# A change to a kernel

A Trainium2 kernel in Tile. Each change is traced through the code before it is run; then its result is given, and at the end why.

## The inputs

From the reference program:

~~~python
D_MODEL = 1024
BATCH = 1
SEQ = 2048
DEPTH = 1
CHUNK = 64
MIX_WIDTH = D_MODEL
POOL_WIDTH = MIX_WIDTH // 2
POOL_WINDOWS = (2, 4, 8, 16)
POOL_GROUPS = len(POOL_WINDOWS)
POOL_GROUP_DIM = POOL_WIDTH // POOL_GROUPS
DN_WIDTH = MIX_WIDTH - POOL_WIDTH
DN_HEADS = 4
DN_HEAD_DIM = DN_WIDTH // DN_HEADS
CONV_K = 4
IN_COLS = POOL_WIDTH + 4 * DN_WIDTH + 2 * DN_HEADS
MEM_LEN = 256
XA_HEADS = 4
XA_HEAD_DIM = D_MODEL // XA_HEADS
D_FF = 4 * D_MODEL
EPS = 1e-6
kernel_name = "hymba_pool_gdn_memxattn_layer"
_drawn_inputs = setup_inputs
def setup_inputs(seed: int = 0) -> dict:
    key = jax.random.key(seed)
    ks = jax.random.split(key, 24)
    def nrm(k, shape, scale):
        return jax.random.normal(k, shape, jnp.float32) * scale
    def gain(k, shape):
        return 1.0 + 0.05 * jax.random.normal(k, shape, jnp.float32)
    L = DEPTH
    return {
        "x": nrm(ks[0], (BATCH, SEQ, D_MODEL), 1.0),
        "mem": nrm(ks[1], (BATCH, MEM_LEN, D_MODEL), 1.0),
        "norm_mix_g": gain(ks[2], (L, D_MODEL)),
        "w_in": nrm(ks[3], (L, D_MODEL, IN_COLS), D_MODEL ** -0.5),
        "w_pool": nrm(ks[4], (L, POOL_GROUPS, POOL_GROUP_DIM, POOL_GROUP_DIM), POOL_GROUP_DIM ** -0.5),
        "pool_scale": gain(ks[5], (L, POOL_WIDTH)),
        "conv_w": nrm(ks[6], (L, CONV_K, 3 * DN_WIDTH), CONV_K ** -0.5),
        "a_log": jnp.log(jax.random.uniform(ks[7], (L, DN_HEADS), jnp.float32, 1.0, 16.0)),
        "dt_bias": 0.5 + 0.1 * jax.random.normal(ks[8], (L, DN_HEADS), jnp.float32),
        "dn_out_norm_g": gain(ks[9], (L, DN_HEAD_DIM)),
        "w_out": nrm(ks[10], (L, MIX_WIDTH, D_MODEL), MIX_WIDTH ** -0.5),
        "norm_xattn_g": gain(ks[11], (L, D_MODEL)),
        "mem_norm_g": gain(ks[12], (L, D_MODEL)),
        "w_xq": nrm(ks[13], (L, D_MODEL, D_MODEL), D_MODEL ** -0.5),
        "w_xk": nrm(ks[14], (L, D_MODEL, D_MODEL), D_MODEL ** -0.5),
        "w_xv": nrm(ks[15], (L, D_MODEL, D_MODEL), D_MODEL ** -0.5),
        "w_xo": nrm(ks[16], (L, D_MODEL, D_MODEL), D_MODEL ** -0.5),
        "norm_mlp_g": gain(ks[17], (L, D_MODEL)),
        "w_up": nrm(ks[18], (L, D_MODEL, D_FF), D_MODEL ** -0.5),
        "w_down": nrm(ks[19], (L, D_FF, D_MODEL), D_FF ** -0.5),
        "final_norm_g": gain(ks[20], (D_MODEL,)),
    }
def setup_inputs(seed=0):
    import zlib
    import numpy as np
    out = dict(_drawn_inputs(seed))
    spreads = {}
    factors = {'dt_bias': 8.0,
     'dn_out_norm_g': 3.243,
     'norm_xattn_g': 8.0,
     'mem_norm_g': 8.0,
     'norm_mlp_g': 6.526}
    for name, (base, spread) in spreads.items():
        noise = np.random.default_rng([zlib.crc32(name.encode()), seed]).standard_normal(out[name].shape)
        drawn = base * np.exp(spread * noise) if base else spread * noise
        out[name] = __import__('jax').numpy.asarray(drawn.astype(out[name].dtype))
    for name, factor in factors.items():
        out[name] = (out[name] * factor).astype(out[name].dtype)
    return out
~~~

## The kernel

This version passes the check below. Parts that the changes do not touch are left out, as marked.

~~~python
from contextlib import ExitStack
import concourse.bass as bass
import concourse.tile as tile
from concourse import bass_utils, mybir
from concourse.masks import make_identity
from concourse._compat import with_exitstack
F32 = mybir.dt.float32
F32R = mybir.dt.float32r
BF16 = mybir.dt.bfloat16
AF = mybir.ActivationFunctionType
ALU = mybir.AluOpType
P = 128
S = 2048
D = 1024
DFF = 4096
MEM = 256
H = 4
TB = 512
NB = S // TB
NT = TB // P
KC = D // P
EPS = 1e-6
WINDOWS = (2, 4, 8, 16)
C_U, C_Q, C_K, C_V, C_Z = 0, 512, 1024, 1536, 2048
SW = 1056
G1, K1, K2, Q1, V1, HN, VO, TS, ND, PD = 3, 3, 2, 4, 5, (17, 17, 17, 16), 4, 0, 3, 1
@with_exitstack
def hymba_layer(ctx: ExitStack, tc: tile.TileContext, x, mem, norm_mix_g, w_in, w_pool, pool_scale, conv_w,
# ... lines 29 to 34 left out
    const = ctx.enter_context(tc.tile_pool(name="const", bufs=1))
    wp = ctx.enter_context(tc.tile_pool(name="wp", bufs=3))
    sm = ctx.enter_context(tc.tile_pool(name="sm", bufs=2))
    dram = ctx.enter_context(tc.tile_pool(name="dram", bufs=1, space=bass.MemoryType.DRAM))
    ps_acc = ctx.enter_context(tc.tile_pool(name="ps_acc", bufs=4, space=bass.MemoryType.PSUM))
    ps_tr = ctx.enter_context(tc.tile_pool(name="ps_tr", bufs=2, space=bass.MemoryType.PSUM))
    ps_dl = ctx.enter_context(tc.tile_pool(name="ps_dl", bufs=2, space=bass.MemoryType.PSUM))
    yT_d = [dram.tile([D, TB], F32, tag=f"yT_d{i}", name=f"yT_d{i}") for i in range(NB)]
    wop_d = dram.tile([TB, D], F32, tag="wop_d", name="wop_d")
    wqk_d = dram.tile([D, D], F32, tag="wqk_d", name="wqk_d")
    vwo_d = dram.tile([D, D], F32, tag="vwo_d", name="vwo_d")
    kTm_d = dram.tile([D, MEM], F32, tag="kTm_d", name="kTm_d")
    vTm_d = dram.tile([D, MEM], F32, tag="vTm_d", name="vTm_d")
    h_d = [dram.tile([TB, D], F32, tag=f"h_d{i}", name=f"h_d{i}") for i in range(NB)]
    n3_d = [dram.tile([D, TB], F32, tag=f"n3_d{i}", name=f"n3_d{i}") for i in range(NB)]
    nT_d = [dram.tile([4, 2, P, 1024], F32, tag=f"nT_d{i}", name=f"nT_d{i}") for i in range(NB // 2)]
    wdT_d = [dram.tile([4, 2, P, 1024], F32, tag=f"wdT_d{i}", name=f"wdT_d{i}") for i in range(DFF // D)]
    def acc_tile(nm):
        return ps_acc.tile([P, 512], F32, tag="acc", name=nm)
    def tr_tile(nm):
        return ps_tr.tile([P, 512], F32, tag="tr", name=nm)
    def dl_tile(nm):
        return ps_dl.tile([P, 512], F32, tag="dl", name=nm)
    ident = const.tile([P, P], F32, tag="ident", name="ident")
    make_identity(nc, ident)
    ones = const.tile([P, P], F32, tag="ones", name="ones")
    nc.vector.memset(ones, 1.0)
    mhalf = const.tile([P, 16], F32, tag="mhalf", name="mhalf")
    nc.vector.memset(mhalf, -0.5)
    def wsplit(src, a, n, nm):
        raw = wp.tile([P, SW], F32, tag="w32", name=f"ws_{nm}")[:, :a * n]
        nc.sync.dma_start(raw.rearrange("p (a n) -> p a n", a=a), src)
        hi = wp.tile([P, SW], F32R, tag="whi", name=f"wh_{nm}")[:, :a * n]
        lo = wp.tile([P, SW], F32R, tag="wlo", name=f"wl_{nm}")[:, :a * n]
        split_ps(hi, lo, raw)
        return hi.rearrange("p (a n) -> p a n", a=a), lo.rearrange("p (a n) -> p a n", a=a)
    def split_ps(hi, lo, ps, gain=None):
        if gain is None:
            nc.scalar.copy(hi, ps)
            nc.vector.tensor_tensor(lo, ps, hi.bitcast(F32), ALU.subtract)
        else:
            nc.scalar.activation(hi, ps, AF.Copy, scale=gain)
            nc.vector.scalar_tensor_tensor(lo, ps, gain, hi.bitcast(F32), ALU.mult, ALU.subtract)
    def mm3(ps, lh, ll, rh, rl, first, last):
        nc.tensor.matmul(ps, lhsT=lh, rhs=rh, start=first, stop=False)
        nc.tensor.matmul(ps, lhsT=lh, rhs=rl, start=False, stop=False)
        nc.tensor.matmul(ps, lhsT=ll, rhs=rh, start=False, stop=last)
    def powmh(dst, src, add):
        nc.scalar.activation(dst, src, AF.Copy, bias=add)
        nc.gpsimd.tensor_tensor(dst, dst, mhalf[:, :dst.shape[-1]], ALU.pow)
    def rms_scale(dst, src, nm):
        ss = sm.tile([P, 1], F32, tag="ss", name=f"ss_{nm}", bufs=4)
        nc.scalar.activation(dst, src, AF.Square, scale=1.0 / 32, accum_out=ss)
        rs = sm.tile([P, 1], F32, tag="rs", name=f"rs_{nm}", bufs=4)
        powmh(rs, ss, EPS)
        return rs
    w_in_v = w_in.rearrange("(k p) c -> p k c", p=P)
    hctx = ctx.enter_context(ExitStack())
    hp = hctx.enter_context(tc.tile_pool(name="hp", bufs=8, side="right"))
    rctx = ctx.enter_context(ExitStack())
    xp = rctx.enter_context(tc.tile_pool(name="xp", bufs=4, side="right"))
    cvp = rctx.enter_context(tc.tile_pool(name="cvp", bufs=2, side="right"))
    with ExitStack() as actx:
        dp = actx.enter_context(tc.tile_pool(name="dp", bufs=1))
        d2 = actx.enter_context(tc.tile_pool(name="d2", bufs=2))
        def transposed_operand(src_tiles, ntok, gain, nm):
            res = []
            per = 512 // ntok
            for d0 in range(0, KC, per):
                hi = hp.tile([P, 512], F32R, tag="hhi", name=f"hhi_{nm}_{d0}")
                lo = hp.tile([P, 512], F32R, tag="hlo", name=f"hlo_{nm}_{d0}")
                for dd in range(per):
# ... lines 107 to 112 left out
                    res.append((hi[:, sl], lo[:, sl]))
            return res
        threads = []
        def step():
            for th in list(threads):
                try:
                    next(th)
                except StopIteration:
                    threads.remove(th)
        def dense(gen):
            for _ in gen:
                step()
        def hold(n):
            for _ in range(n):
                yield
        class Blk:
            pass
        def x_load(b):
            bk = Blk()
            bk.xts = []
            for t in range(NT):
                xt = xp.tile([P, D], F32, tag="xt", name=f"xt_{b}_{t}")
                nc.sync.dma_start(xt, x[b * TB + t * P:b * TB + (t + 1) * P, :])
                jk = d2.tile([P, D], BF16, tag="jk", name=f"jk_{b}_{t}", bufs=1)
                rs = rms_scale(jk, xt, f"x{b}_{t}")
                nc.vector.tensor_scalar_mul(xt, xt, rs)
                bk.xts.append(xt)
            return bk
        gst = dp.tile([P, P], F32, tag="wpT", name="gst", bufs=2)[:KC, :]
        nc.scalar.dma_start(gst, norm_mix_g.rearrange("o (k p) -> (o k) p", p=P))
# ... lines 143 to 145 left out
        g_mix = const.tile([P, KC], F32, tag="g_mix", name="g_mix")
        nc.vector.tensor_copy(g_mix, gps[:, :KC])
        ws0 = [wsplit(w_in_v[:, 4 * i:4 * i + 4, C_Z + 256:C_Z + 520], 4, 264, f"in0_{C_Z + 256}_{i}") for i in range(2)]
        inc4 = dp.tile([P, H, P], F32, tag="inc4", name="inc4")
# ... lines 150 to 152 left out
        gt = dp.tile([P, P], F32, tag="gt", name="gt")
# ... lines 154 to 156 left out
        gtr = dp.tile([P, P], F32R, tag="gtr", name="gtr")
        nc.gpsimd.tensor_copy(gtr, gt)
        offm = dp.tile([P, P], F32, tag="offm", name="offm")
# ... lines 160 to 162 left out
        invc = dp.tile([P, 16], F32, tag="invc", name="invc")
        for j in range(16):
            nc.vector.memset(invc[:, j:j + 1], 1.0 / (j + 1))
        Sst = dp.tile([P, H, P], F32, tag="Sst", name="Sst")
        Dm = dp.tile([P, 16, P], F32, tag="Dm", name="Dm")
        nc.vector.memset(Dm, 0.0)
        halo = dp.tile([P, 12, 3], F32, tag="halo", name="halo")
        nc.vector.memset(halo, 0.0)
        uhalo = dp.tile([P, 4, 15], F32, tag="uhalo", name="uhalo")
        nc.vector.memset(uhalo, 0.0)
        VR = 77
        vec = const.tile([P, VR], F32, tag="vec", name="vec")
# ... lines 175 to 177 left out
        dtb = const.tile([P, H], F32, tag="dtb", name="dtb")
        nega = const.tile([P, H], F32, tag="nega", name="nega")
        def load_consts():
            vst = dp.tile([P, P], F32, tag="wpl", name="vst", bufs=2)[:VR, :]
# ... lines 182 to 220 left out
        def gates(b, bk):
# ... lines 222 to 224 left out
            ab = sm.tile([P, NT, 8], F32, tag="ab", name=f"ab_{b}")
            nc.vector.scalar_tensor_tensor(ab, ba, -1.0, ba, ALU.mult, ALU.max)
            nc.scalar.activation(ab, ab, AF.Exp, scale=-1.0)
            mnb = sm.tile([P, NT, H], F32, tag="mnb", name=f"mnb_{b}")
            nc.vector.tensor_scalar_min(mnb, bb, 0.0)
            nc.scalar.activation(mnb, mnb, AF.Exp)
            den = sm.tile([P, NT, H], F32, tag="den", name=f"den_{b}")
            nc.vector.tensor_scalar_add(den, ab[:, :, 0:4], 1.0)
            nc.vector.reciprocal(den, den)
            beta = sm.tile([P, NT, H], F32, tag="beta", name=f"beta_{b}")
            nc.vector.tensor_tensor(beta, mnb, den, ALU.mult)
            nc.scalar.activation(ab, ab, AF.Ln, bias=1.0)
            gg = sm.tile([P, NT, H], F32, tag="gg", name=f"gg_{b}")
            nc.vector.scalar_tensor_tensor(gg, aa, 0.0, ab[:, :, 4:8], ALU.max, ALU.add)
            nc.vector.tensor_tensor(gg, gg, nega.unsqueeze(1).broadcast_to([P, NT, H]), ALU.mult)
            lnb = sm.tile([P, NT, H], F32, tag="lnb", name=f"lnb_{b}")
            nc.vector.scalar_tensor_tensor(lnb, bb, 0.0, ab[:, :, 0:4], ALU.min, ALU.subtract)
            bk.at = at = [dp.tile([P, H, P], F32, tag=f"at{t}", name=f"at{t}_{b}") for t in range(NT)]
            gs = [sm.tile([P, NT, H], F32R, tag=f"gs{i}", name=f"gs{i}_{b}", bufs=1) for i in range(2)]
            nc.scalar.copy(gs[0], gg)
            nc.vector.tensor_tensor(gs[1], gg, gs[0].bitcast(F32), ALU.subtract)
            def masked(t):
                res = []
                for i, tag in enumerate(("gm", "hx")):
                    m_ = d2.tile([P, H, P], F32R, tag=tag, name=f"gm{i}_{b}_{t}")
                    nc.gpsimd.tensor_tensor(m_, inc4, gs[i].bitcast(F32)[:, t, :].unsqueeze(2).broadcast_to([P, H, P]),
                                            ALU.mult)
                    res.append(m_)
                return res
            ms_ = [masked(0), masked(1)]
            yield from hold(G1)
# ... lines 256 to 260 left out
            dec = sm.tile([P, 3, NT, H], F32, tag="dec", name=f"dec_{b}")
            nc.scalar.activation(dec.rearrange("p a t h -> p (a t h)"), pg[:, :48], AF.Exp)
            bk.gam, tail, bk.tot = dec[:, 0], dec[:, 1], dec[:, 2]
            bk.ngam = sm.tile([P, NT, H], F32, tag="ngam", name=f"ngam_{b}")
            nc.vector.tensor_scalar_mul(bk.ngam, bk.gam, -1.0)
            bk.kds = sm.tile([P, NT, H], F32, tag="kds", name=f"kds_{b}")
# ... lines 267 to 279 left out
        def conv_silu(b, ps, ch, dst):
            raw = cvp.tile([P, 527], F32, tag="raw", name=f"raw_{b}_{ch}")
            nc.gpsimd.tensor_copy(raw[:, 0:3], halo[:, ch, :])
            nc.scalar.copy(raw[:, 3:515], ps)
            if b < NB - 1:
                nc.gpsimd.tensor_copy(halo[:, ch, :], raw[:, 512:515])
            ac = cvp.tile([P, 527], F32, tag="cac", name=f"cac_{b}_{ch}")
            a5 = ac[:, :512]
            nc.vector.tensor_scalar_mul(a5, raw[:, 0:512], g_cv[:, 0, ch:ch + 1])
            for j in range(1, 4):
                nc.vector.scalar_tensor_tensor(a5, raw[:, j:j + 512], g_cv[:, j, ch:ch + 1], a5, ALU.mult, ALU.add)
            nc.scalar.activation(dst, a5, AF.Silu)
        def tok_major(src, nm):
            pt = tr_tile(nm)
            for t in range(NT):
                nc.tensor.transpose(pt[:, t * P:(t + 1) * P], src[:, t * P:(t + 1) * P], ident)
            return pt
        def sumsq(pt, nm):
            ss = sm.tile([P, NT], F32, tag="sq4", name=f"sq4_{nm}", bufs=6)
            for t in range(NT):
                jk = d2.tile([P, P], BF16, tag="jq", name=f"jq_{nm}_{t}")
                nc.scalar.activation(jk, pt[:, t * P:(t + 1) * P], AF.Square, accum_out=ss[:, t:t + 1])
            return ss
        def k_head(b, bk, h, ps):
            sT = cvp.tile([P, 527], F32, tag="sT", name=f"sTk_{b}_{h}")
# ... lines 305 to 308 left out
            rk = sm.tile([P, NT], F32, tag="rk", name=f"rk_{b}_{h}", bufs=4)
# ... lines 310 to 322 left out
        def q_head(b, bk, h, ps):
            conv_silu(b, ps, h, bk.qT[:, h, :])
            yield from hold(Q1)
            pt = tok_major(bk.qT[:, h, :], f"ptq_{b}_{h}")
            ss = sumsq(pt, f"q{b}_{h}")
            nc.gpsimd.tensor_scalar(bk.sq[:, :, h], ss, float(P), float(P) * EPS, ALU.mult, ALU.add)
            bk.nq += 1
        def v_head(b, bk, h, ps):
            sT = cvp.tile([P, 527], F32, tag="sT", name=f"sTv_{b}_{h}")
            conv_silu(b, ps, 8 + h, sT[:, :512])
            yield from hold(V1)
            pt = tok_major(sT, f"ptv_{b}_{h}")
            nc.scalar.copy(bk.vv[:, h], pt.rearrange("p (t c) -> p t c", t=NT))
            bk.nv += 1
        def inverse(b, bk):
# ... lines 338 to 340 left out
            UT = bk.UT = dp.tile([P, 16, P], F32, tag="UT", name=f"UT_{b}")
# ... lines 342 to 348 left out
            ub = dp.tile([64, 32, 32], F32, tag="ub", name=f"ub_{b}")
            dU = dram.tile([4, 16, 32, 32], F32, tag="dU", name=f"dU_{b}", bufs=2)
# ... lines 351 to 354 left out
            xb = dp.tile([64, 32, 32], F32, tag="xb", name=f"xb_{b}")
            nc.gpsimd.memset(xb, 0.0)
            nc.gpsimd.memset(xb.rearrange("p r c -> p (r c)")[:, 0:1024:33], 1.0)
            tb = dp.tile([64, 256], F32, tag="tb", name=f"tb_{b}")
# ... lines 359 to 365 left out
            dX = dram.tile([4, 16, 32, 32], F32, tag="dX", name=f"dX_{b}", bufs=2)
# ... lines 367 to 373 left out
        def horner(b, bk, ts):
            UT = bk.UT
            for t in ts:
# ... lines 377 to 380 left out
                dT = d2.tile([P, H, P], F32, tag="gm", name=f"dT_{b}_{t}")
# ... lines 382 to 387 left out
                vT = d2.tile([P, H, P], F32, tag="vT", name=f"vT_{b}_{t}")
# ... lines 389 to 391 left out
                for it in range(3):
# ... lines 393 to 397 left out
                    if it < 2:
                        nx = d2.tile([P, H, P], F32, tag="hx", name=f"hx_{b}_{t}_{it}")
# ... lines 400 to 405 left out
        def qk(b, bk):
            while bk.nq < H or bk.nk < H or not hasattr(bk, "UT"):
                yield
            nc.gpsimd.tensor_tensor(bk.sq, bk.sq, mhalf.rearrange("p (t h) -> p t h", t=NT), ALU.pow)
            for t in range(NT):
                pq = dl_tile(f"pq_{b}_{t}")
                for h in range(H):
                    nc.tensor.matmul(pq[:, h * P:(h + 1) * P], lhsT=bk.kT[:, h, t * P:(t + 1) * P],
                                     rhs=bk.qT[:, h, t * P:(t + 1) * P], start=True, stop=True)
                nc.vector.tensor_tensor(bk.at[t], pq.rearrange("p (h c) -> p h c", h=H), bk.at[t], ALU.mult)
                yield
            bk.qk = True
        def chain(b, bk):
# ... lines 419 to 421 left out
            for t in range(NT):
# ... lines 423 to 426 left out
                if not fst:
# ... lines 428 to 438 left out
                    oq = d2.tile([P, H, P], F32, tag="oq", name=f"oq_{b}_{t}", bufs=1)
# ... lines 440 to 446 left out
                wv = d2.tile([P, H, P], F32, tag="wv", name=f"wv_{b}_{t}")
# ... lines 448 to 471 left out
        def y_tile(b, bk, t):
            vv, sq, zt = bk.vv, bk.sq, bk.zt
            ov = vv[:, :, t, :]
            ms = sm.tile([P, H], F32, tag="ms", name=f"ms_{b}_{t}", bufs=4)
            for h in range(H):
                jk = d2.tile([P, P], BF16, tag="jq", name=f"jo_{b}_{t}_{h}")
                nc.scalar.activation(jk, vv[:, h, t, :], AF.Square, accum_out=ms[:, h:h + 1])
            s2 = sm.tile([P, H], F32, tag="s2", name=f"s2_{b}_{t}", bufs=4)
# ... lines 480 to 493 left out
            yst = d2.tile([P, H, P], F32, tag="wv", name=f"yst_{b}_{t}")
            nc.scalar.activation(yst, py.rearrange("p (h c) -> p h c", h=H), AF.Copy, scale=g_dn)
            nc.scalar.dma_start(yT_d[b][TB:D, t * P:(t + 1) * P].rearrange("(h p) s -> p h s", p=P), yst)
        def pool_group(b, g, ps):
            w = WINDOWS[g]
            raw = cvp.tile([P, 527], F32, tag="raw", name=f"rawu_{b}_{g}")
# ... lines 500 to 504 left out
            while sh < w:
                nxt = cvp.tile([P, 527], F32, tag="cac" if sh in (1, 4) else "sT", name=f"pl_{b}_{g}_{sh}")
                off += sh
                nc.gpsimd.tensor_tensor(nxt[:, off:527], cur[:, off:527], cur[:, off - sh:527 - sh], ALU.add)
                cur, sh = nxt, sh * 2
            po = cvp.tile([P, 527], F32, tag="cac", name=f"po_{b}_{g}")
            nc.vector.scalar_tensor_tensor(po[:, 0:512], cur[:, 15:527], 1.0 / w, raw[:, 15:527],
# ... lines 512 to 517 left out
        def ht(nm):
            hcnt[0] ^= 1
            return hp.tile([P, 512], F32, tag="hhi" if hcnt[0] else "hlo", name=nm)
        def w_pool_out():
            def transposed(g):
                wpl = dp.tile([P, P], F32, tag="wpl", name=f"wpl_{g}", bufs=2)
                nc.sync.dma_start(wpl, w_pool[g])
                pwt = tr_tile(f"pwt_{g}")
                nc.tensor.transpose(pwt[:, :P], wpl, ident)
                wpT = dp.tile([P, P], F32, tag="wpT", name=f"wpT_{g}", bufs=2)
                nc.scalar.activation(wpT, pwt[:, :P], AF.Copy, scale=g_psc[:, g:g + 1])
                return wpT
            nxt = transposed(0)
            yield
            for g in range(4):
                wpT = nxt
                if g < 3:
                    nxt = transposed(g + 1)
                for hf in range(2):
                    wo = ht(f"wo_{g}_{hf}")
                    nc.sync.dma_start(wo, w_out[g * P:(g + 1) * P, hf * 512:(hf + 1) * 512])
                    wn = ht(f"wn_{g}_{hf}")
                    pw = acc_tile(f"pw_{g}_{hf}")
                    nc.tensor.matmul(pw, lhsT=wpT, rhs=wo, start=True, stop=True)
                    nc.scalar.copy(wn, pw)
                    nc.scalar.dma_start(wop_d[g * P:(g + 1) * P, hf * 512:(hf + 1) * 512], wn)
                yield
        def mem_proj(wsrc, dst, nm):
            mts = []
            for t in range(2):
                ss = sm.tile([P, 2], F32, tag="ss2", name=f"ss2_{nm}_{t}")
                halves = []
                for i in range(2):
                    mt = ht(f"mt_{nm}_{t}_{i}")
                    nc.sync.dma_start(mt, mem[t * P:(t + 1) * P, i * 512:(i + 1) * 512])
                    jk = d2.tile([P, 512], BF16, tag="jk", name=f"jkm_{nm}_{t}_{i}", bufs=1)
                    nc.scalar.activation(jk, mt, AF.Square, scale=1.0 / 32, accum_out=ss[:, i:i + 1])
                    halves.append(mt)
                rs = sm.tile([P, 1], F32, tag="rs", name=f"rsm_{nm}_{t}", bufs=4)
# ... lines 557 to 563 left out
            for d0 in range(0, KC, 2):
                hi = hp.tile([P, 512], F32R, tag="hhi", name=f"mhi_{nm}_{d0}")
                lo = hp.tile([P, 512], F32R, tag="hlo", name=f"mlo_{nm}_{d0}")
# ... lines 567 to 590 left out
        def mem_load(src, nm):
            sv = src.rearrange("(k p) m -> p k m", p=P)
            res = []
            for i in range(4):
                raw = ht(f"{nm}st_{i}")
                nc.sync.dma_start(raw.rearrange("p (k m) -> p k m", k=2), sv[:, 2 * i:2 * i + 2, :])
                hi = hp.tile([P, 512], F32R, tag="hhi", name=f"{nm}hi_{i}")
                lo = hp.tile([P, 512], F32R, tag="hlo", name=f"{nm}lo_{i}")
                split_ps(hi, lo, raw)
                res += [(hi[:, c * MEM:(c + 1) * MEM], lo[:, c * MEM:(c + 1) * MEM]) for c in range(2)]
            return res
        def mem_qk():
            kTm = mem_load(kTm_d, "lk")
            wq_v = w_xq.rearrange("(k p) c -> p k c", p=P)
            wqk_v = wqk_d.rearrange("(k p) c -> p k c", p=P)
            def prep(h):
                qs = []
                for i in range(4):
                    q_ = ht(f"wq_{h}_{i}").rearrange("p (k e) -> p k e", k=2)
                    nc.sync.dma_start(q_, wq_v[:, 2 * i:2 * i + 2, h * 256:(h + 1) * 256])
                    qs.append(q_)
                wqT = []
                for e in range(2):
                    hi = wp.tile([P, SW], F32R, tag="whi", name=f"wqh_{h}_{e}")
                    lo = wp.tile([P, SW], F32R, tag="wlo", name=f"wql_{h}_{e}")
                    for i in range(2):
                        pt = tr_tile(f"pwq_{h}_{e}_{i}")
                        for k in range(4):
                            nc.tensor.transpose(pt[:, k * P:(k + 1) * P],
                                                qs[2 * i + k // 2][:, k % 2, e * P:(e + 1) * P], ident)
                        split_ps(hi[:, i * 512:(i + 1) * 512], lo[:, i * 512:(i + 1) * 512], pt)
                    wqT.append((hi, lo))
                return wqT
            for h in range(H):
                wqT = prep(h)
                yield
                for k in range(KC):
                    ps = acc_tile(f"pqk_{h}_{k}")
                    for e in range(2):
                        kh, kl = kTm[2 * h + e]
                        mm3(ps[:, :MEM], wqT[e][0][:, k * P:(k + 1) * P], wqT[e][1][:, k * P:(k + 1) * P],
                            kh, kl, e == 0, e == 1)
                    if k % 2 == 0:
                        og = ht(f"og_{h}_{k}").rearrange("p (k m) -> p k m", k=2)
                    nc.scalar.copy(og[:, k % 2, :], ps[:, :MEM])
                    if k % 2 == 1:
                        nc.scalar.dma_start(wqk_v[:, k - 1:k + 1, h * MEM:(h + 1) * MEM], og)
                    if k % 4 == 3:
                        yield
        def mem_vo():
            vTm = mem_load(vTm_d, "lv")
            for h in range(H):
                ws = [wsplit(w_xo[(2 * h + e) * P:(2 * h + e + 1) * P, :].unsqueeze(1), 1, D, f"xo_{h}_{e}")
                      for e in range(2)]
                for mc in range(2):
                    for hf in range(2):
                        og = ht(f"ov_{h}_{mc}_{hf}")
                        ps = acc_tile(f"pvo_{h}_{mc}_{hf}")
                        for e in range(2):
                            vh, vl = vTm[2 * h + e]
                            mm3(ps, vh[:, mc * P:(mc + 1) * P], vl[:, mc * P:(mc + 1) * P],
                                ws[e][0][:, 0, hf * 512:(hf + 1) * 512], ws[e][1][:, 0, hf * 512:(hf + 1) * 512],
                                e == 0, e == 1)
                        nc.scalar.copy(og, ps)
                        nc.scalar.dma_start(vwo_d[(2 * h + mc) * P:(2 * h + mc + 1) * P, hf * 512:(hf + 1) * 512], og)
                    yield
        for b in range(NB):
            bk = nxt_blk
            bk.nk = bk.nq = bk.nv = bk.nz = 0
            bk.T = set()
            bk.hn = transposed_operand(bk.xts, TB, g_mix, f"x{b}")
            if b == 0:
                load_consts()
            bk.zt = [dp.tile([P, H, P], F32, tag=f"zt{t}", name=f"zt{t}_{b}") for t in range(NT)]
            bk.ba = sm.tile([P, NT, 8], F32, tag="ba", name=f"ba_{b}")
            def z2_done(t, ps, bk=bk):
                nc.scalar.activation(bk.zt[t][:, 2:4, :], ps[:, 0:256].rearrange("p (h c) -> p h c", c=P), AF.Silu)
                nc.vector.tensor_copy(bk.ba[:, t, :], ps[:, 256:264])
            def z1_done(t, ps, bk=bk):
                nc.scalar.activation(bk.zt[t][:, 0:2, :], ps[:, 0:256].rearrange("p (h c) -> p h c", c=P), AF.Silu)
                bk.nz += 1
            dense(proj_tm(b, bk, C_Z + 256, 264, z2_done))
            threads.append(gates(b, bk))
            bk.kT = dp.tile([P, H, TB], F32, tag="kT", name=f"kT_{b}")
            bk.kd = dp.tile([P, H, NT, P], F32, tag="kd", name=f"kd_{b}")
            dense(proj_cm(b, bk, C_K, lambda h, ps: threads.append(k_head(b, bk, h, ps))))
            threads.append(inverse(b, bk))
            bk.qT = dp.tile([P, H, TB], F32, tag="qT", name=f"qT_{b}")
            bk.sq = sm.tile([P, NT, H], F32, tag="sq", name=f"sq_{b}")
            dense(proj_cm(b, bk, C_Q, lambda h, ps: threads.append(q_head(b, bk, h, ps))))
            threads.append(qk(b, bk))
            bk.vv = dp.tile([P, H, NT, P], F32, tag="vv", name=f"vv_{b}")
            dense(proj_cm(b, bk, C_V, lambda h, ps: threads.append(v_head(b, bk, h, ps))))
            threads.append(chain(b, bk))
            dense(proj_cm(b, bk, C_U, lambda g, ps: pool_group(b, g, ps)))
            dense(proj_tm(b, bk, C_Z, 256, z1_done))
            if b + 1 < NB:
                nxt_blk = x_load(b + 1)
            if b == 0:
                dense(mem_proj(w_xk, kTm_d, "xk"))
                dense(w_pool_out())
            elif b == 1:
                dense(mem_proj(w_xv, vTm_d, "xv"))
            elif b == 2:
                dense(mem_qk())
            else:
                while any(th.gi_code.co_name.endswith("_head") for th in threads):
                    step()
                rctx.close()
                opp = rctx.enter_context(tc.tile_pool(name="opp", bufs=8, side="right", reuse_waits="tile"))
        def op_tile(b, nm):
            pool = opp if b % 2 == 0 else hp
            return (pool.tile([P, TB], F32R, tag="hhi", name=f"{nm}h"),
                    pool.tile([P, TB], F32R, tag="hlo", name=f"{nm}l"))
        def gemm_tm(op, wsrc, nk, evac, nm, split_end=False):
            for hf in range(2):
                pss = [acc_tile(f"{nm}a{hf}_{t}") for t in range(NT)]
                def part(t, k2, wh, wl):
                    for kk in range(2):
                        k = k2 + kk
                        oh, ol = op[k]
                        mm3(pss[t], oh[:, t * P:(t + 1) * P], ol[:, t * P:(t + 1) * P], wh[:, kk, :], wl[:, kk, :],
                            k == 0, k == nk - 1)
                end = nk - 4 if split_end and hf == 1 else nk
                for k2 in range(0, end, 2):
                    wh, wl = wsplit(wsrc(k2, hf), 2, 512, f"{nm}{hf}_{k2}")
                    for t in range(NT):
                        part(t, k2, wh, wl)
                    yield
                ws = [wsplit(wsrc(k2, hf), 2, 512, f"{nm}{hf}_{k2}") for k2 in range(end, nk, 2)]
                for t in range(NT):
                    for i, (wh, wl) in enumerate(ws):
                        part(t, end + 2 * i, wh, wl)
                    evac(t, hf, pss[t])
        def row_pair(w):
            v = w.rearrange("(k p) c -> p k c", p=P)
            return lambda k2, hf: v[:, k2:k2 + 2, hf * 512:(hf + 1) * 512]
        def norm_T(b, gain, key):
            hs, nm = st[b]["h"], f"{key}{b}"
            ts = []
            for t in range(NT):
                hn_ = bp["tp"].tile([P, D], F32, tag="hn", name=f"hn{nm}_{t}", bufs=4)
                rs = rms_scale(hn_, hs[t], f"{nm}_{t}")
                nc.vector.tensor_scalar_mul(hn_, hs[t], rs)
                ts.append(hn_)
            res = st[b][key] = []
            yield from hold(ND)
            for d in range(KC):
                hi, lo = op_tile(b, f"{nm}_{d}")
                pt = tr_tile(f"pn{nm}_{d}")
                for t in range(NT):
                    nc.tensor.transpose(pt[:, t * P:(t + 1) * P], ts[t][:, d * P:(d + 1) * P], ident)
                split_ps(hi, lo, pt, gain[:, d:d + 1])
                res.append((hi, lo))
                if d % 2 == 1:
                    yield
        def norm_raw(b):
            hs, nm = st[b]["h"], f"m{b}"
            ts = []
            for t in range(NT):
                hn_ = bp["tp"].tile([P, D], F32, tag="hn", name=f"hn{nm}_{t}", bufs=4)
                rs = rms_scale(hn_, hs[t], f"{nm}_{t}")
                nc.vector.tensor_scalar_mul(hn_, hs[t], rs)
                ts.append(hn_)
                nc.sync.dma_start(h_d[b][t * P:(t + 1) * P, :], hs[t])
            yield from hold(ND)
            for d in range(KC):
                pt = tr_tile(f"pn{nm}_{d}")
                for t in range(NT):
                    nc.tensor.transpose(pt[:, t * P:(t + 1) * P], ts[t][:, d * P:(d + 1) * P], ident)
                nr = bp["ap%d" % (b % 2)].tile([P, TB], F32, tag="ap", name=f"nr{b}_{d}")
                nc.scalar.activation(nr, pt, AF.Copy, scale=g_mlp[:, d:d + 1])
                nc.sync.dma_start(n3_d[b][d * P:(d + 1) * P, :], nr)
                if d % 2 == 1:
                    yield
        def combos(srcs, dst, nm):
            for c in range(4):
                y11, y12, y21, y22 = ys = [bp["prp"].tile([P, TB], F32, tag="pw", name=f"pw_{nm}_{c}_{i}") for i in range(4)]
                for t_, (kh, nh) in zip(ys, ((0, 0), (0, 1), (1, 0), (1, 1))):
                    nc.gpsimd.dma_start(t_, srcs(kh * 4 + c, nh))
                nc.gpsimd.tensor_tensor(y11, y12, y11, ALU.subtract)
                nc.gpsimd.tensor_tensor(y12, y22, y12, ALU.subtract)
                nc.gpsimd.tensor_tensor(y22, y22, y11, ALU.subtract)
                nc.gpsimd.tensor_tensor(y21, y21, y22, ALU.subtract)
                sl = slice(c % 2 * TB, c % 2 * TB + TB)
                for j, t_ in enumerate((y11, y12, y22, y21)):
                    nc.gpsimd.dma_start(dst[j, c // 2, :, sl], t_)
                yield
        def combos_n3(sb):
            return combos(lambda k, nh: n3_d[2 * sb + nh][k * P:(k + 1) * P, :], nT_d[sb], f"n{sb}")
        def combos_wd(g):
            return combos(lambda k, nh: w_down[g * D + k * P:g * D + (k + 1) * P, nh * TB:(nh + 1) * TB], wdT_d[g], f"w{g}")
        st = [dict() for _ in range(NB)]
        bp = {}
        wop_v, wor_v = row_pair(wop_d), row_pair(w_out)
        wqk_r, vwo_r, wdn_r = row_pair(wqk_d), row_pair(vwo_d), row_pair(w_down)
        wup_v = w_up.rearrange("(k p) c -> p k c", p=P)
        def stage_out(b):
            ops = []
            for k2 in range(0, KC, 2):
                for i in range(2):
                    if b == 0:
                        raw = ht(f"ys_{b}_{k2 + i}")
                    else:
                        raw = bp["ap%d" % (b % 2)].tile([P, TB], F32, tag="ap", name=f"ys_{b}_{k2 + i}")
                    (nc.gpsimd if b == 0 else nc.sync).dma_start(raw, yT_d[b][(k2 + i) * P:(k2 + i + 1) * P, :])
                    hi, lo = op_tile(b, f"y{b}_{k2 + i}")
                    split_ps(hi, lo, raw)
                    ops.append((hi, lo))
                yield
            def load_h():
                if "h" not in st[b]:
                    hs = [bp["hpl"].tile([P, D], F32, tag="h", name=f"h{b}_{t}") for t in range(NT)]
                    parts = ((nc.sync, 0, 512), (nc.gpsimd, 512, D)) if b == 0 else ((nc.gpsimd, 0, D),)
                    for eng, c0, c1 in parts:
                        for t in range(NT):
                            eng.dma_start(hs[t][:, c0:c1], x[b * TB + t * P:b * TB + (t + 1) * P, c0:c1])
                    st[b]["h"] = hs
                return st[b]["h"]
            if "hpl" in bp:
                load_h()
            def evac(t, hf, ps):
                hs = load_h()
                sl = slice(hf * 512, (hf + 1) * 512)
                nc.vector.tensor_tensor(hs[t][:, sl], ps, hs[t][:, sl], ALU.add)
            yield from gemm_tm(ops, lambda k2, hf: wop_v(k2, hf) if k2 < 4 else wor_v(k2, hf), KC, evac, f"o{b}")
        def stage_sc(b):
            prs = st[b]["pr"] = [[None] * NT for _ in range(2)]
            def evac(t, hf, ps):
                psv = ps.rearrange("p (h m) -> p h m", h=2)
                pr = bp["ap%d" % (b % 2)].tile([P, TB], F32, tag="ap", name=f"pr{b}_{t}_{hf}")
                pr = pr.rearrange("p (h m) -> p h m", h=2)
                prs[hf][t] = pr
                mx = sm.tile([P, 2], F32, tag="mx", name=f"mx{b}_{t}_{hf}", bufs=4)
                nc.vector.tensor_reduce(mx, psv, mybir.AxisListType.X, ALU.max)
                nc.vector.tensor_scalar_mul(mx, mx, -0.0625)
                sx = sm.tile([P, 2], F32, tag="sx", name=f"sx{b}_{t}_{hf}", bufs=4)
                for i in range(2):
                    nc.scalar.activation(pr[:, i, :], psv[:, i, :], AF.Exp, bias=mx[:, i:i + 1],
                                         scale=0.0625, accum_out=sx[:, i:i + 1])
                nc.vector.reciprocal(sx, sx)
                for i in range(2):
                    nc.vector.tensor_scalar_mul(pr[:, i, :], pr[:, i, :], sx[:, i:i + 1])
            yield from gemm_tm(st[b]["q"], wqk_r, KC, evac, f"s{b}")
        def stage_pt(b):
            prs = st[b]["pr"]
            pT = st[b]["pT"] = []
            yield from hold(PD)
            for c in range(KC):
                hi, lo = op_tile(b, f"p{b}_{c}")
                pt = tr_tile(f"pp{b}_{c}")
                for t in range(NT):
                    nc.tensor.transpose(pt[:, t * P:(t + 1) * P],
                                        prs[c // 4][t][:, c // 2 % 2, c % 2 * P:c % 2 * P + P], ident)
                split_ps(hi, lo, pt)
                pT.append((hi, lo))
                if c % 2 == 1:
                    yield
        def stage_pv(b):
            hs = st[b]["h"]
            def evac(t, hf, ps):
                sl = slice(hf * 512, (hf + 1) * 512)
                nc.vector.tensor_tensor(hs[t][:, sl], ps, hs[t][:, sl], ALU.add)
            yield from gemm_tm(st[b]["pT"], vwo_r, KC, evac, f"v{b}")
        first = stage_out(0)
        for n, _ in enumerate(mem_vo()):
            step()
            if n >= VO:
                next(first)
        for _ in range(4):
            if threads:
                next(first)
                step()
                for _ in range(TS):
                    step()
        while threads:
            step()
    bp["hpl"] = ctx.enter_context(tc.tile_pool(name="hpl", bufs=8, reuse_waits="tile"))
    bctx = ctx.enter_context(ExitStack())
    for nm, nb_ in (("tp", 4), ("ap1", 8), ("prp", 8), ("ap0", 8)):
        bp[nm] = bctx.enter_context(tc.tile_pool(name=nm, bufs=nb_, reuse_waits="tile"))
    def run(main, *sides):
        for _ in main:
            for sd in sides:
                next(sd, None)
        for sd in sides[:1]:
            for _ in sd:
                pass
    def chain_of(*gens):
        for g_ in gens:
            yield from g_
    bg = chain_of(combos_wd(0), combos_wd(1), combos_wd(2), combos_wd(3), combos_n3(0))
    def slow():
        while True:
            for _ in range(3):
                yield
            next(bg, None)
    bgs = slow()
    run(first)
    run(stage_out(1), norm_T(0, g_xat, "q"), bgs)
    run(stage_sc(0), norm_T(1, g_xat, "q"), bgs)
    run(stage_sc(1), stage_pt(0), bgs)
    run(stage_pv(0), stage_pt(1), bgs)
    run(stage_pv(1), norm_raw(0), bgs)
    run(stage_out(2), norm_raw(1), bgs)
    run(stage_out(3), norm_T(2, g_xat, "q"), bgs)
    run(stage_sc(2), norm_T(3, g_xat, "q"), bgs)
    run(stage_sc(3), stage_pt(2), bgs)
    run(stage_pv(2), stage_pt(3), bgs)
    run(stage_pv(3), norm_raw(2), bgs)
    for _ in bg:
        pass
    for _ in norm_raw(3):
        pass
    for _ in combos_n3(1):
        pass
    bctx.close()
    rctx.close()
    hctx.close()
    ap_ = ctx.enter_context(tc.tile_pool(name="ap", bufs=10, reuse_waits="tile"))
    wx = ctx.enter_context(tc.tile_pool(name="wx", bufs=2, reuse_waits="tile"))
    tr = ctx.enter_context(tc.tile_pool(name="tr", bufs=4, reuse_waits="tile"))
    gfp = ctx.enter_context(tc.tile_pool(name="gfp", bufs=1, reuse_waits="tile"))
    win = [ctx.enter_context(tc.tile_pool(name=f"win{i}", bufs=2, side="right", reuse_waits="tile")) for i in range(2)]
    gfin = gfp.tile([P, D], F32, tag="gfin", name="gfin")
    nc.sync.dma_start(gfin, final_norm_g.partition_broadcast(P))
    ORDER = (1, 2, 6, 7, 5, 4, 3)
    steps = [(sb, g, kind, j) for sb in range(NB // 2) for g in range(DFF // D) for kind in ("u", "d") for j in ORDER]
    mac = {}
    def macro(n):
        return mac.setdefault(steps[n][:3], {})
    def wtile(pool, tag, nm, dt=F32, **kw):
        return pool.tile([P, 1024], dt, tag=tag, name=nm, **kw)
    nraw = [0]
    def loads(n):
        sb, g, kind, j = steps[n]
        m, nm = macro(n), f"{n}"
        if kind == "u" and j in (1, 2, 6):
            for q in {1: ("11",), 2: ("12",), 6: ("21", "22")}[j]:
                k0, f0 = (4 if q[1] == "2" else 0), g * D + (TB if q[0] == "2" else 0)
                m[q] = []
                for i in range(2):
                    t_ = wp.tile([P, SW], F32, tag=("w32", "whi", "wlo")[nraw[0] % 3], name=f"x{q}_{nm}_{i}")[:, :1024]
                    nraw[0] += 1
                    nc.sync.dma_start(t_.rearrange("p (k f) -> p k f", k=2), wup_v[:, k0 + 2 * i:k0 + 2 * i + 2, f0:f0 + TB])
                    m[q].append(t_)
        T = m.setdefault("T", {})[j] = []
        for i in range(2):
            t_ = wtile(tr, "tr", f"t_{nm}_{i}")
            if j in (1, 2, 3):
                kh, nh = {1: (0, 0), 2: (1, 0), 3: (1, 1)}[j]
                k0 = kh * TB + i * 2 * P
                if kind == "u":
                    src = n3_d[2 * sb + nh][k0:k0 + 2 * P, :]
                else:
                    src = w_down[g * D + k0:g * D + k0 + 2 * P, nh * TB:(nh + 1) * TB]
                nc.sync.dma_start(t_.rearrange("p (k n) -> p k n", k=2), src.rearrange("(k p) n -> p k n", p=P))
            else:
                nc.sync.dma_start(t_, (nT_d[sb] if kind == "u" else wdT_d[g])[{5: 0, 7: 1, 6: 2, 4: 3}[j], i])
            T.append(t_)
    def prep(n):
        sb, g, kind, j = steps[n]
        m, nm = macro(n), f"{n}"
        if kind == "d" and j == 1:
            up = mac[(sb, g, "u")]
            m["11"], m["12"], m["21"], m["22"] = up["c11"], up["c21"], up["c12"], up["c22"]
        eng = nc.gpsimd if kind == "u" else nc.vector
        if j == 6:
            m["N"] = []
            for i in range(2):
                if kind == "u":
                    n_ = wx.tile([P, 1024], F32, tag="wn", name=f"n_{nm}_{i}", bufs=2)
                else:
                    n_ = wtile(ap_, "a", f"n_{nm}_{i}")
                m["N"].append(n_)
                eng.tensor_tensor(n_, m["21"][i], m["22"][i], ALU.add)
            for i in range(2):
                eng.tensor_tensor(m["21"][i], m["11"][i], m["21"][i], ALU.subtract)
                eng.tensor_tensor(m["11"][i], m["N"][i], m["11"][i], ALU.subtract)
        if j == 7:
            for i in range(2):
                eng.tensor_tensor(m["12"][i], m["12"][i], m["11"][i], ALU.subtract)
        raw = m[{1: "11", 2: "12", 6: "11", 7: "21", 5: "N", 4: "22", 3: "12"}[j]]
        S, T = m.setdefault("S", {}).setdefault(j, []), m.setdefault("TT", {}).setdefault(j, [])
        w_ = win[(n + 1) % 2]
        for i in range(2):
            for res, src, a, b in ((S, raw[i], "sh", "sl"), (T, m["T"][j][i], "th", "tl")):
                hi, lo = wtile(w_, a, f"{a}_{nm}_{i}", F32R), wtile(w_, b, f"{b}_{nm}_{i}", F32R)
                split_ps(hi, lo, src)
                res.append((hi, lo))
    def h_load(sb):
        hs = []
        for b in (2 * sb, 2 * sb + 1):
            for t in range(NT):
                h_ = bp["hpl"].tile([P, D], F32, tag="h", name=f"hm{b}_{t}")
                nc.sync.dma_start(h_, h_d[b][t * P:(t + 1) * P, :])
                hs.append(h_)
        return hs
    def finish(sb, t, h_):
        jk = gfp.tile([P, D], BF16, tag="fj", name=f"fj{sb}_{t}")
        rs = rms_scale(jk, h_, f"f{sb}_{t}")
        nc.vector.scalar_tensor_tensor(h_, h_, rs, gfin, ALU.mult, ALU.mult)
        nc.sync.dma_start(out[sb * D + t * P:sb * D + (t + 1) * P, :], h_)
    hcur = [None]
    def matmuls(n):
        sb, g, kind, j = steps[n]
        m, nm = macro(n), f"{n}"
        if kind == "d" and g == 0 and j == 1:
            hcur[0] = h_load(sb)
        S, T = m["S"].pop(j), m["TT"].pop(j)
        alpha = j in (1, 6, 7, 4)
        key = "A" if alpha else "B"
        first = j in (1, 2, 5)
        last = j in (4, 2, 3)
        if first:
            if alpha:
                m[key] = [acc_tile(f"A{nm}_{t}") for t in range(4)]
            else:
                m[key] = [(tr_tile if t < 2 else dl_tile)(f"B{nm}_{t}") for t in range(4)]
        for t in range(4):
            ps = m[key][t]
            for c in range(4):
                sh, sl = S[c // 2]
                th, tl = T[c // 2]
                a0, b0 = c % 2 * TB + t * P, c % 2 * TB
                for i_, (l_, r_) in enumerate(((sh, th), (sh, tl), (sl, th))):
                    nc.tensor.matmul(ps, lhsT=l_[:, a0:a0 + P], rhs=r_[:, b0:b0 + TB],
                                     start=first and c == 0 and i_ == 0, stop=last and c == 3 and i_ == 2,
                                     skip_group_check=True)
            (evac_up if kind == "u" else evac_down)(n, j, t, ps)
    def evac_up(n, j, t, ps):
        m, nm = macro(n), f"{n}"
        q = {1: "c11", 2: "c11", 6: "c12", 7: "c22", 5: "c22", 4: "c21", 3: "c12"}[j]
        if t == 0 and q not in m:
            m[q] = [wtile(ap_, "a", f"{q}_{nm}_{i}") for i in range(2)]
        whole = m[q][t // 2]
        o_ = whole[:, t % 2 * TB:t % 2 * TB + TB]
        if j in (1, 6, 7):
            nc.scalar.copy(o_, ps)
        elif j == 4:
            nc.scalar.activation(o_, ps, AF.Relu)
            if t % 2 == 1:
                nc.scalar.activation(whole, whole, AF.Square)
        else:
            nc.vector.tensor_tensor(o_, ps, o_, ALU.add)
            if t % 2 == 1:
                nc.scalar.activation(whole, whole, AF.Relu)
                nc.scalar.activation(whole, whole, AF.Square)
    def evac_down(n, j, t, ps):
        sb, g, kind, _ = steps[n]
        hs = hcur[0]
        r, c0 = {1: (0, 0), 2: (0, 0), 6: (0, 1), 7: (4, 1), 5: (4, 1), 4: (4, 0), 3: (0, 1)}[j]
        h_ = hs[r + t]
        sl = slice(c0 * TB, c0 * TB + TB)
        nc.vector.tensor_tensor(h_[:, sl], ps, h_[:, sl], ALU.add)
        if g == DFF // D - 1 and j in (4, 3):
            finish(sb, r + t, h_)
# ... lines 1048 to 1056 left out
_INS = ['x', 'mem', 'norm_mix_g', 'w_in', 'w_pool', 'pool_scale', 'conv_w', 'a_log', 'dt_bias', 'dn_out_norm_g',
        'w_out', 'norm_xattn_g', 'mem_norm_g', 'w_xq', 'w_xk', 'w_xv', 'w_xo', 'norm_mlp_g', 'w_up', 'w_down',
        'final_norm_g']
_OUTS = [((1, S, D), 'float32')]
def kernel(**inputs):
# ... lines 1062 to 1068 left out
    for name in _INS:
        a = _np.ascontiguousarray(inputs[name])
        arrays[f"in_{name}_dram"] = a
        args.append(nc.dram_tensor(f"in_{name}_dram", a.shape, _mybir.dt.from_np(a.dtype), kind="ExternalInput").ap())
    for i, (shape, dtype) in enumerate(_OUTS):
        dt = _mybir.dt.from_np(_np.dtype(dtype))
        args.append(nc.dram_tensor(f"out_{i}_dram", shape, dt, kind="ExternalOutput").ap())
# ... lines 1076 to 1078 left out
    got = tuple(r.results[0][f"out_{i}_dram"] for i in range(len(_OUTS)))
    return got[0]
~~~

## The check

Each version is built for the chip and then run in the instruction-level simulator with its race detector on. The run must end, and the outputs must be finite and agree with the reference within bounds. A version can fail by a data race, a semaphore race, a deadlock, NaN or inf, wrong values, a read of memory that it has not written, or a refusal by the build. The simulator fills memory that was never written with NaN and refuses most reads of bytes that still belong to an earlier tile. Tile gives a tile its slot at its first write; tiles of one tag take their slots in the order in which the code first writes them, while other ready work may be reordered; a deadlock over slots is found when the kernel is built.

## Change 1, to the kernel above

~~~diff
--- before.py
+++ after.py
@@ -764,10 +764,17 @@
                 if d % 2 == 1:
                     yield
         def combos(srcs, dst, nm):
-            for c in range(4):
-                y11, y12, y21, y22 = ys = [bp["prp"].tile([P, TB], F32, tag="pw", name=f"pw_{nm}_{c}_{i}") for i in range(4)]
+            def fetch(c):
+                ys = [bp["prp"].tile([P, TB], F32, tag="pw", name=f"pw_{nm}_{c}_{i}") for i in range(4)]
                 for t_, (kh, nh) in zip(ys, ((0, 0), (0, 1), (1, 0), (1, 1))):
                     nc.gpsimd.dma_start(t_, srcs(kh * 4 + c, nh))
+                return ys
+            nxt = fetch(0)
+            yield
+            for c in range(4):
+                y11, y12, y21, y22 = nxt
+                if c < 3:
+                    nxt = fetch(c + 1)
                 nc.gpsimd.tensor_tensor(y11, y12, y11, ALU.subtract)
                 nc.gpsimd.tensor_tensor(y12, y22, y12, ALU.subtract)
                 nc.gpsimd.tensor_tensor(y22, y22, y11, ALU.subtract)
@@ -882,7 +889,7 @@
     bg = chain_of(combos_wd(0), combos_wd(1), combos_wd(2), combos_wd(3), combos_n3(0))
     def slow():
         while True:
-            for _ in range(3):
+            for _ in range(2):
                 yield
             next(bg, None)
     bgs = slow()
~~~

### Trace

1. The diff, hunk by hunk.
   - Hunk 1, `combos`: the four `pw` tiles and their `nc.gpsimd.dma_start` loads move into `fetch(c)`. `fetch(0)` runs first and is followed by a new `yield`. In the loop, `fetch(c + 1)` is written ahead of the subtractions of c. It touches pool `prp`, tag `pw` (8 slots of [128, 512] F32), and reads `w_down` or `n3_d` through `srcs`.
   - Hunk 2, `slow`: `range(3)` becomes `range(2)`. It touches no buffer, only how often `next(bg)` runs.

2. Slots of `pw`. `fetch(0)` takes 4 and `fetch(1)` takes 4, which fills 8. `fetch(2)` comes in trip c=1 and needs the slots of c=0. Their last readers are the four `nc.gpsimd.dma_start(dst[j, ...], t_)` of trip 0, written before it. At the last trip, c=3, nothing is fetched. The next combo's `fetch(0)` reuses the slots of c=2, whose stores are also written earlier. No tile waits for a later instruction, so there is no slot cycle.

3. In-place arithmetic. y11 = y12-y11, y12 = y22-y12, y22 = y22-y11 and y21 = y21-y22 are unchanged, and `nxt` is rebound only after it is unpacked. The tiles of c and c+1 are distinct. Tile orders these Pool subtractions and the DMAs by dependency. This closes.

4. Does the background chain still reach each source after its writer? `w_down` is an input, so `combos_wd` is safe at any time. `combos_n3(0)` reads `n3_d[2 * sb + nh]`, that is `n3_d[0]` and `n3_d[1]`. Their only writer is `nc.sync.dma_start(n3_d[b][...], nr)` in `norm_raw(b)`. The position must be counted.

5. Calls of `bgs`: one for each yield of the main generator. `gemm_tm` gives 4 yields for each hf, so 8; `stage_out` adds 4 for its operands, so 12. `run(first)` has no sides. Running totals: stage_out(1) 1-12, stage_sc(0) 13-20, stage_sc(1) 21-28, stage_pv(0) 29-36, stage_pv(1) 37-44, stage_out(2) 45-56.

6. Writers. `norm_raw(0)` is a side of stage_pv(1): `hold(ND)` takes 3 nexts (37-39), then d pairs fall at 40, 41, 42 and 43. `norm_raw(1)` is a side of stage_out(2): holds at 45-47, d=0,1 at 48, 2,3 at 49, 4,5 at 50, 6,7 at 51. In `run` the norm side steps before `bgs` within a call.

7. The old schedule. `slow` with 3 gives `next(bg)` number k at call 3k+1 (4, 7, 10). Each combo had 4 yields, so `combos_n3(0)` began at k=17, call 52. That is one call after `norm_raw(1)` finished at 51, so all rows were already written in program order.

8. The new schedule. With 2, k falls at call 2k+1 (3, 5, 7). Each combo now has 1+4 = 5 yields, so four `combos_wd` take k=1 to 20. k=21 ends `combos_wd(3)` and enters `combos_n3(0)`, at call 2*21+1 = 43. The extra yields delay it by 4 steps, but the faster rate outweighs that.

9. At call 43 `fetch(0)` traces loads of `n3_d[0]` rows of k=0 and k=4, written at calls 40 and 42, and of `n3_d[1]` rows of k=0 and k=4. `norm_raw(1)` is first advanced at call 45, and its first n3 store is at 48. So these loads precede every write of tile `n3_d[1]` in program order. Tile derives dependencies from the order in which accesses are traced, so the later store becomes a write after the read and the load cannot wait for it.

10. Further trips: `fetch(1)` at call 45 and `fetch(2)` at 47 also precede 48. `fetch(3)` at 49 wants k=3, written at 49 just before, and k=7, written only at 51. Thus most `n3_d[1]` reads are early.

11. Could another writer cover `n3_d[1]`? Each `n3_d{i}` has its own tag, allocated once with bufs=1, and no other printed line writes it. The trailing `combos_n3(1)` runs after `norm_raw(3)` is drained, and is sound.

12. Weighing. Slots and arithmetic hold. The fetch of `n3_d[1]` at call 43 is certain on every schedule and comes first. The bytes are never written at that point. If the read itself were let through, the NaN fill would travel through the subtractions into `nT_d[0]` and the MLP. The forecast is a read of unwritten memory, with NaN as the less likely label.

Verdict before the run: it reads memory that it has not written, or goes out of bounds (chance of passing: 3 in 100).

### Result

The version produced NaN or inf.

~~~text
NonfiniteError: n3_d1_89 has 65536 nan elements, 100%
~~~

## Trying a fix

Steps 8 and 9 found this fault: the NaN source `n3_d1_89` is `n3_d[1]`, and 65536 elements is one 128 by 512 block of its fetch. `combos_n3` must wait until both `norm_raw` writers are traced; a gate there keeps the prefetch and `range(2)`.

~~~diff
--- before.py
+++ after.py
@@ -764,4 +764,5 @@
                 if d % 2 == 1:
                     yield
+            st[b]["n3"] = True
         def combos(srcs, dst, nm):
             def fetch(c):
@@ -785,5 +786,7 @@
                 yield
         def combos_n3(sb):
-            return combos(lambda k, nh: n3_d[2 * sb + nh][k * P:(k + 1) * P, :], nT_d[sb], f"n{sb}")
+            while not all("n3" in st[2 * sb + i] for i in range(2)):
+                yield
+            yield from combos(lambda k, nh: n3_d[2 * sb + nh][k * P:(k + 1) * P, :], nT_d[sb], f"n{sb}")
         def combos_wd(g):
             return combos(lambda k, nh: w_down[g * D + k * P:g * D + (k + 1) * P, nh * TB:(nh + 1) * TB], wdT_d[g], f"w{g}")
~~~

`norm_raw(1)` yields last at call 51 and sets its flag at 52, so the gated `fetch(0)` is traced at call 53, after all its stores. `combos_n3(1)` follows drained writers, so neither gate spins forever. `pw` still needs at most 8 live slots, each freed by earlier stores. The remaining risk is an unseen deadlock between the prefetch loads and other Pool work, which the first failure may have hidden; it looks small. Chance of passing: 91 in 100.

The patched version passed the check.

The run confirms that the flag gate in `combos_n3` cures the fault, with `fetch` and `range(2)` kept; the patched version was not run on a chip. It does not show which lines a narrower gate could spare: the advances of `bg` at calls 43 to 51 only poll, although every `n3_d[0]` row is traced by call 43.

## Why change 1 failed

The rule comes from the code: the generator order is the program order. Tile orders accesses to the same bytes as they are traced, so by itself it makes a load wait, for the bytes that it reads, only for stores traced before it. Before the change the call count alone kept that order: `combos_n3(0)` was entered at call 52, one call after the last store to `n3_d[1]`. On a chip (not run) the DMA would fetch whatever HBM held, and wrong operands would reach `nT_d[0]`.

The trace in hindsight. The cause was reached, but the outcome was named wrongly. Steps 8 and 9 decided it. The recount agrees on 3k+1 and 2k+1, on calls 52, 43, 48 and 51, and on the early reads in step 10, seven of the eight `n3_d[1]` slices. Step 12 is false in "with NaN as the less likely label": the run reported a `NonfiniteError`. The patched version, which keeps `fetch` and `range(2)`, supports steps 2 and 3: neither the slots nor the prefetch order fails the check. No step rested on left-out lines.

To carry over. When a change alters how often a background generator is advanced or how many yields it has, recount the call at which each of its reads is traced against the call that traces the write of the bytes it reads.
